# A change to a kernel

A Trainium2 kernel in raw Bass. Each change is traced through the code before it is run; then its result is given, and at the end why.

## The inputs

From the reference program:

~~~python
D_MODEL = 1024
BATCH = 1
SEQ = 512
DEPTH = 1
D_MIX = D_MODEL
D_LRU = D_MIX // 2
D_CONV = D_MIX - D_LRU
LRU_HEADS = 8
LRU_HEAD_DIM = D_LRU // LRU_HEADS
LRU_CONV_WIDTH = 4
LRU_C = 8.0
LRU_A_MIN = 0.9
LRU_A_MAX = 0.999
CONV_GROUPS = 8
CONV_GROUP_DIM = D_CONV // CONV_GROUPS
CONF_KERNEL = 31
PEER_HEADS = 8
PEER_N_KEYS = 128
PEER_N_EXPERTS = PEER_N_KEYS ** 2
PEER_D_QUERY = 256
PEER_HALF = PEER_D_QUERY // 2
PEER_TOPK = 16
PEER_BLOCK = 128
EPS = 1e-6
DEPTH_2 = 2
N_A_LAYERS = (DEPTH_2 + 1) // 2
N_B_LAYERS = DEPTH_2 - N_A_LAYERS
HEAD_DIM = 64
N_HEADS = D_MODEL // HEAD_DIM
N_KV = 4
GQA_R = N_HEADS // N_KV
KV_DIM = N_KV * HEAD_DIM
NUM_BUCKETS = 32
MAX_DISTANCE = 2048
CMP_BLOCK = 32
CMP_STRIDE = 16
CMP_HIDDEN = 256
SEL_BLOCK = 64
SEL_TOPN = 8
SEL_Q_CHUNK = 16
FORCE_BONUS = 100.0
WIN = 256
BAND_BLOCK = 128
DILATIONS = ((128, 1), (512, 4), (2048, 16))
N_DIL = len(DILATIONS)
FFN_HIDDEN = -(-8 * D_MODEL // (3 * 256)) * 256
RMS_EPS = 1e-6
def setup_inputs(seed=0):
    out = dict(first_inputs(seed))
    for name, value in second_inputs(seed + 1).items():
        if name != "x":
            out[name + "_2"] = value
    return out
def setup_inputs(seed=0):
    import zlib
    import numpy as np
    out = dict(_drawn_inputs(seed))
    spreads = {}
    factors = {'lru_b_rg': 6.112,
     'lru_b_ig': 5.395,
     'beta_lru': 2.999,
     'beta_conv': 2.772,
     'a_b_gate_2': 3.275,
     'a_pe_k_2': 8.0,
     'kv_norm_2': 4.103}
    for name, (base, spread) in spreads.items():
        noise = np.random.default_rng([zlib.crc32(name.encode()), seed]).standard_normal(out[name].shape)
        drawn = base * np.exp(spread * noise) if base else spread * noise
        out[name] = __import__('jax').numpy.asarray(drawn.astype(out[name].dtype))
    for name, factor in factors.items():
        out[name] = (out[name] * factor).astype(out[name].dtype)
    return out
~~~

## The kernel

This version passes the check below. Parts that the changes do not touch are left out, as marked.

~~~python
from contextlib import ExitStack
import numpy as np
import concourse.bass as bass
from concourse import mybir
P = 128
ALU = mybir.AluOpType
ACT = mybir.ActivationFunctionType
F32 = mybir.dt.float32
F32R = mybir.dt.float32r
I32 = mybir.dt.int32
U32 = mybir.dt.uint32
AX_X = mybir.AxisListType.X
T = 512
TT = T // P
D = 1024
DK = D // P
# ... lines 17 to 20 left out
PH, NKEY, TOPK = 8, 128, 16
SLOTS = PH * TOPK
HP = 2 * PH
NH, DH, NKV = 16, 64, 4
GR = NH // NKV
FK = 2816 // P
NBUCKET = 32
NCMP = (T - 32) // 16 + 1
CMP_POS = 32
# ... lines 30 to 38 left out
CMP_LEN, CMP_COLS = 62, 55
# ... lines 40 to 48 left out
for _name, _n in (("mix_g", DK), ("lru_w", LRU_TAPS * LK), ("lru_b", LK), ("b_rg", 2 * LK), ("b_ig", 2 * LK),
                  ("lam", 2 * LK), ("conf_w", CONF_TAPS * LK), ("conf_b", LK), ("conf_g", LK), ("conf_nb", LK),
                  ("beta_lru", LK), ("beta_conv", LK), ("ffn_g", DK), ("fin1_g", DK), ("a_mix_g", DK),
                  ("b_mix_g", DK), ("a_ffn_g", DK), ("b_ffn_g", DK), ("kv_g", DK), ("fin2_g", DK)):
# ... lines 53 to 55 left out
RING = 4
STREAM = (("w_in", 16, DK), ("w_out", 8, DK), ("w_q", 16, DK), ("a_in", 20, DK), ("a_out", 8, DK),
          ("a_up", 44, DK), ("a_down", 16, 11), ("kv", 12, DK), ("b_q", 24, DK), ("b_out", 8, DK),
          ("b_up", 44, DK), ("b_down", 16, 11))
FIRST_UNIT, FIRST_TILE = {}, {}
_u = _o = 0
for _name, _n, _k in STREAM:
    FIRST_UNIT[_name], FIRST_TILE[_name] = _u, _o
    _u += _n
    _o += _n // 2 if _k == 11 else _n
# ... lines 66 to 72 stand in the diff
         ("kv", DK), ("b_mix", DK), ("b_ffn", DK), ("fin2", DK))
STATS = [x for x, _ in NORMS if x != "b_mix"]
NORM_TILES = sum(x for _, x in NORMS)
SPLIT = (("a_in", "a_mix"), ("a_up", "a_ffn"), ("a_down", None), ("kv", "kv"), ("b_q", "b_mix"),
         ("b_up", "b_ffn"), ("b_down", None))
def spread(ap, n):
    return ap.unsqueeze(len(ap.shape)).broadcast_to(list(ap.shape) + [n])
class Steps:
    def __init__(self, eng, sem):
        self.eng, self.sem, self.base, self.k = eng, sem, 0, 0
    def do(self, ins):
        ins.then_inc(self.sem, 1)
        self.k += 1
    def settle(self, apart=None):
        self.eng.wait_ge(self.sem, self.base + self.k)
# ... lines 88 to 95 left out
        self.before = self.s.base, self.s.k
# ... lines 97 to 104 left out
def program(nc, t):
    with ExitStack() as ctx:
        def sb(name, shape, dtype=F32):
            return ctx.enter_context(nc.sbuf_tensor(name, shape, dtype))
        def sem(name):
            return ctx.enter_context(nc.semaphore(name))
        ps = ctx.enter_context(nc.psum_tensor("ps", [P, 8, 512], F32))
# ... lines 112 to 116 left out
        rstd = sb("rstd", [P, T])
        std = sb("std", [P, T])
        ring = sb("ring", [P, RING, 11 * P])
# ... lines 120 to 123 left out
        tcmp = sb("tcmp", [P, NH, CMP_COLS])
        arena_at = nc.sbuf_base
        arena = sb("arena", [P, ARENA])
        rows_dram = nc.dram_tensor("bias_rows", (NH, ROWLEN), F32).ap()
        ident = consts[:, 0:P]
# ... lines 129 to 137 left out
            def take(self, *shape):
                size = int(np.prod(shape))
                ap = arena[:, self.at:self.at + size]
                self.at += size
                assert self.at <= ARENA, self.at
                names = "abcd"[:len(shape)]
                if len(shape) > 1:
                    ap = ap.rearrange(f"p ({' '.join(names)}) -> p {' '.join(names)}",
                                      **dict(zip(names[:-1], shape[:-1])))
                return ap
        class Pieces:
            def __init__(self, parts):
                self.parts = parts
            def __getitem__(self, at):
                _, x, cols = at
# ... lines 153 to 155 left out
        def bank(b):
            return ps[:, b, :]
        m = Region()
        xpad = m.take(LK, T + LRU_TAPS - 1)
        gpad = m.take(LK, T + CONF_TAPS - 1)
        sigb = m.take(LK, T)
        gelug = m.take(LK, T)
        xc = m.take(LK, T)
        cacc = m.take(LK, T)
        gw = m.take(4 * LK, P)
        rgate = m.take(2, LK, T)
        igate = m.take(2, LK, T)
        tanh_la = m.take(2, LK, T)
        wrk = m.take(2, LK, T)
        lamw = m.take(6, 2 * LK)
        onehot = tanh_la.rearrange("p a b c -> p (a b c)")[:, 0:ROWLEN]
# ... lines 172 to 200 stand in the diff
        hg = a.take(2, 2, 2, 2 * NCMP)
        kcmp = a.take(2, NCMP)
        vcmp = a.take(256)
        gateA = a.take(TT, 3 * NH)
        w2 = a.take(2, 2, DH)
        pe2 = a.take(2, CMP_POS)
        wg = a.take(DK, 3 * NH)
        after = a.at
        w1 = a.take(2, CMP_POS // 2, 256)
        cin = a.take(2, NKV, NCMP * 16)
        a2 = Region(after)
        pA, ptA = a2.take(3, 2 * 928), a2.take(2, 16 * P)
        mxA, denA, invA = a2.take(3, 2, 3), a2.take(3, 2, 3), a2.take(3, 2, 3)
        assert max(a.at, a2.at) <= ARENA - 4 * 11 * P
# ... lines 215 to 222 left out
        at = [arena_at + 4 * f.at + 4 * x for x in (0, FK * T)] + [arena_at + 4 * (ARENA - 11 * P * x) for x in (4, 2)]
# ... lines 224 to 233 left out
        x_in, vec_in, const_in, gw_in, onehot_in, rel_in = (sem(x) for x in (
            "x_in", "vec_in", "const_in", "gw_in", "onehot_in", "rel_in"))
        w_landed = [sem(f"w_landed{j}") for j in range(RING)]
        unit_done = sem("unit_done")
        tile_drained = sem("tile_drained")
        split_hi, split_lo = sem("split_hi"), sem("split_lo")
        n_split_hi, n_split_lo = sem("n_split_hi"), sem("n_split_lo")
        gated_ready, hid_hi_ready, hid_ready = sem("gated_ready"), sem("hid_hi_ready"), sem("hid_ready")
        sq_ready, ms_ready, std_ready, n_ready = sem("sq_ready"), sem("ms_ready"), sem("std_ready"), sem("n_ready")
        dve_step, act_step = sem("dve_step"), sem("act_step")
        rel_neg, row_ready, row_copied, rows_stored = sem("rel_neg"), sem("row_ready"), sem("row_copied"), sem("rows_stored")
        gw_zero, pads, gb_in = sem("gw_zero"), sem("pads"), sem("gb_in")
        sigb_ready, glu_ready, xpad_ready, gelug_ready, xc_ready = (sem(x) for x in (
            "sigb_ready", "glu_ready", "xpad_ready", "gelug_ready", "xc_ready"))
        gates_ready, gates_read, a_ready, w_ready, root_ready = (sem(x) for x in (
            "gates_ready", "gates_read", "a_ready", "w_ready", "root_ready"))
        lam_in, lam_e, lam_u, lam_ln, lam_c = (sem(x) for x in ("lam_in", "lam_e", "lam_u", "lam_ln", "lam_c"))
        ylru_ready, conv_ready, mean_ready, cen_ready, censq_ready, var_ready, cstd_ready, cn_ready, yconv_ready = (
            sem(x) for x in ("ylru_ready", "conv_ready", "mean_ready", "cen_ready", "censq_ready", "var_ready",
                             "cstd_ready", "cn_ready", "yconv_ready"))
        out_done = sem("out_done")
        def wait_tile(eng, o):
            eng.wait_ge(tile_drained, o - 3)
# ... lines 257 to 270 left out
        def norm_root(act, name):
            act.wait_ge(ms_ready, norm_index[name] + 1)
            act.activation(std[:, :], bank(4), ACT.Sqrt, bias=eps).then_inc(std_ready, 1)
        def norm_mean(pe, name, ones):
            for k in range(dict(NORMS)[name]):
                pe.wait_ge(sq_ready, squared[name] + k + 1)
                mm = pe.matmul(bank(4), ones, sq[:, k, :], start=k == 0, stop=k == dict(NORMS)[name] - 1)
            mm.then_inc(ms_ready, 1)
# ... lines 279 to 281 left out
        def norm_scale(dve, step, name, src, gain, dst, again=False, split=False):
            if not again:
                dve.wait_ge(std_ready, norm_index[name] + 1)
                step.do(dve.reciprocal(rstd[:, :], std[:, :]))
                step.settle()
            for k in range(len(src)):
                dve.scalar_tensor_tensor(out=dst[k], in0=src[k], scalar=col(gain, k), in1=rstd[:, :],
                                         op0=ALU.mult, op1=ALU.mult).then_inc(n_ready, 1)
                if split and k >= 2:
                    split_rest(dve, name, k - 2)
            if split:
                for k in range(len(src) - 2, len(src)):
# ... lines 294 to 321 stand in the diff
                body(i)
        split_units, split_tiles = {}, {}
        for name, norm in SPLIT:
            split_units[name] = sum(u for x, u, _ in STREAM if x in split_units)
            if norm:
                split_tiles[norm] = DK * len(split_tiles)
        def split_rests(pool, name):
            _, units, kt = next(s for s in STREAM if s[0] == name)
            with pool.Fori(0, units // RING) as i:
                for j in range(RING):
                    pool.wait_ge(split_hi, split_units[name] + RING * i + j + 1)
                    pool.tensor_tensor(w_lo[:, j % 2, 0:kt * P], ring[:, j, 0:kt * P], w_hi[:, j % 2, 0:kt * P],
                                       ALU.subtract).then_inc(split_lo, 1)
        def act_stage(act, name, norm, *drains):
            _, units, kt = next(s for s in STREAM if s[0] == name)
            u0, rounds = FIRST_UNIT[name], units // RING
            def hi(i, no):
                j = no % RING
                act.wait_ge(w_landed[j], 16 * (u0 // RING + 1 + i + no // RING))
                act.wait_ge(unit_done, u0 + RING * i + no - 1)
                act.copy(w_hi[:, j % 2, 0:kt * P], ring[:, j, 0:kt * P]).then_inc(split_hi, 1)
            def body(i, drain, last=False):
                for j in range(RING):
                    if not last or j + 2 < RING:
                        hi(i, j + 2)
                    if drain:
                        drain(i, j)
# ... lines 349 to 352 left out
            ends = [x for x, _ in drains[1:]] + [rounds - 1]
            for (start, drain), end in zip(drains, ends):
                with act.Fori(start, end) as i:
                    body(i, drain)
            body(rounds - 1, drain, last=True)
        def split_input(act, norm):
            for k in range(DK):
                act.wait_ge(n_ready, norm_tiles[norm] + k + 1)
                act.copy(n_hi[:, k, :], n[:, k, :]).then_inc(n_split_hi, 1)
        def stream_split(pe, name, hi, lo):
            _, units, kt = next(s for s in STREAM if s[0] == name)
            o0, c0, two = FIRST_TILE[name], split_units[name], kt == 11
            with pe.Fori(0, units // RING) as i:
                for j in range(RING):
                    if two and j % 2 == 0:
                        pe.wait_ge(tile_drained, o0 + 2 * i + j // 2 - 1)
                    elif not two:
                        wait_tile(pe, o0 + RING * i + j)
                    pe.wait_ge(split_lo, c0 + RING * i + j + 1)
                    for k in range(kt):
                        x, cols = k + kt * (j % 2) if two else k, slice(k * P, (k + 1) * P)
                        for part, (w, r) in enumerate(((w_hi, hi), (w_hi, lo), (w_lo, hi))):
                            mm = pe.matmul(bank(j // 2 if two else j), w[:, j % 2, cols], r[:, x, :],
                                           start=k == 0 and part == 0 and not (two and j % 2),
                                           stop=k == kt - 1 and part == 2 and not (two and not j % 2))
                    mm.then_inc(unit_done, 1)
        def unit_full(eng, name, i, j):
            eng.wait_ge(unit_done, FIRST_UNIT[name] + RING * i + j + 1)
        def add_residual(dve, name):
            kt = next(s for s in STREAM if s[0] == name)[2]
            per, tiles = (2, 2) if kt == 11 else (1, RING)
            with dve.Fori(0, DK // tiles) as i:
                for j in range(tiles):
                    unit_full(dve, name, i, per * j + per - 1)
                    tile = h[:, bass.ds(tiles * i + j, 1), :].rearrange("p a t -> p (a t)")
                    dve.tensor_tensor(tile, bank(j), tile, ALU.add).then_inc(tile_drained, 1)
        def residual_ready(eng, name):
            return lambda k: eng.wait_ge(tile_drained, FIRST_TILE[name] + k + 1)
        def group_std(c):
            return sq[:, LK + c, :]
# ... lines 393 to 441 stand in the diff
            def turn_sum(tt):
                for q in range(2):
                    pe.wait_ge(acc_ready, 2 * tt + q + 1)
# ... lines 445 to 454 stand in the diff
            norm_mean(pe, "fin1", ones_d)
        def peer_act(act):
            norm_squares(act, "ffn", hs, residual_ready(act, "w_out"))
            norm_root(act, "ffn")
# ... lines 459 to 475 stand in the diff
                for q in range(2):
# ... lines 477 to 493 stand in the diff
            for p in range(2):
                step.do(dve.max(topv[:, p, 0:8], scur[:, p, :]))
            step.settle(apart)
            yield
            for p in range(2):
# ... lines 499 to 508 left out
            step.do(dve.tensor_tensor(cand, spread(topv[:, 0, :], TOPK),
# ... lines 510 to 538 left out
            step.do(dve.tensor_reduce(pick, hot, AX_X, ALU.add))
            step.settle()
            dve.scalar_tensor_tensor(out=expert_id[:, tt, TOPK * i:TOPK * i + TOPK],
# ... lines 542 to 546 left out
        def gates(dve, step, tt, i):
            dve.wait_ge(ex_done, tt * ROUNDS + i + 1)
            step.do(dve.tensor_reduce(sm[:, 0:1], ex, AX_X, ALU.add))
            step.settle()
            step.do(dve.reciprocal(sm[:, 1:2], sm[:, 0:1]))
            step.settle()
# ... lines 553 to 583 stand in the diff
                    part = h[:, 4 * q:4 * q + 4, P * tt:P * tt + P]
# ... lines 585 to 597 stand in the diff
            weights(dve, ALL_GROUPS - 1)
            add_sum(TT - 1)
            norm_scale(dve, step, "fin1", hs, "fin1_g", hs)
        def peer_pool(pool):
# ... lines 602 to 619 stand in the diff
            x = "ab".index(l)
            norm_mean(pe, f"{l}_ffn", ones_d)
            pe.wait_ge(n_split_lo, split_tiles[f"{l}_ffn"] + DK)
            stream_split(pe, f"{l}_up", n_hi, n_lo)
            pe.wait_ge(tile_drained, FIRST_TILE[f"{l}_up"] + 2 * FK)
            pe.wait_ge(hid_ready, FK * (x + 1))
            stream_split(pe, f"{l}_down", hid_hi, hid_lo)
        def swiglu_act(act, l):
            act.wait_ge(unit_done, FIRST_UNIT[f"{l}_out"] + DK)
            norm_squares(act, f"{l}_ffn", hs, residual_ready(act, f"{l}_out"))
            norm_root(act, f"{l}_ffn")
            o0 = FIRST_TILE[f"{l}_up"]
            def silus(i, j):
                if j % 2 == 0:
                    unit_full(act, f"{l}_up", i, j)
                    act.wait_ge(tile_drained, o0 + 4 * i + j - 2)
                    act.activation(silu[:, j // 2, :], bank(j), ACT.Silu).then_inc(silu_ready[l], 1)
            act_stage(act, f"{l}_up", f"{l}_ffn", (0, silus))
            act_stage(act, f"{l}_down", None, (0, None))
        def swiglu_dve(dve, step, l):
            x = "ab".index(l)
            norm_scale(dve, step, f"{l}_ffn", hs, f"{l}_ffn_g", ns, split=True)
            with dve.Fori(0, FK // 2) as i:
                for pr in range(2):
# ... lines 644 to 646 left out
                    dve.tensor_tensor(gated[:, pr, :], silu[:, pr, :], bank(2 * pr + 1), ALU.mult).then_inc(tile_drained, 2)
                    hi, lo = (y[:, bass.ds(2 * i + pr, 1), :].rearrange("p a t -> p (a t)") for y in (hid_hi, hid_lo))
                    dve.wait_ge(tile_drained, FIRST_TILE[f"{l}_up"] + 4 * i + 2 * pr + 2)
# ... lines 650 to 662 left out
        for L in (LA, LB):
            (L.scores_ready, L.bank_read, L.max_ready, L.exp_done, L.inv_ready, L.scaled, L.scaled_rest, L.turned,
             L.pt_copied, L.last_copied, L.pv_done, L.o_drained) = (sem(f"{x}_{L.name}") for x in (
# ... lines 666 to 735 left out
        def attn_pe(pe, L):
            bank_of = {}
            def scores(s):
                for x, (name, half) in enumerate(PE_ORDER[L.name]):
                    b = branches(L, s, half)[name]
                    if s:
                        pe.wait_ge(L.bank_read, PER * (s - 1) + READS_BEFORE[L.name][x])
                    if (name, half) == (0, 0):
                        pe.wait_ge(L.scores_ready, PER * s + 2)
                    pe.matmul(b.scores, b.q, b.keys, start=True, stop=True).then_inc(L.scores_ready, 1)
            def turn(s):
                for c, chunk in enumerate(turn_chunks(L, s)):
# ... lines 748 to 755 left out
                    for x, (_, (at, width, _)) in enumerate(chunk):
                        tr = pe.transpose(ps[0:width, 4 + no % 2, P * x:P * x + P], L.p[:, s % 3, at:at + width], ident)
                    tr.then_inc(L.turned, 1)
            def values(s):
# ... lines 760 to 766 left out
                order, _ = turn_list(L, s)
                sides = [[(x, b) for x, (half, b) in enumerate(order) if half == side] for side in range(2)]
                for y in range(len(sides[0])):
                    for half in range(2):
                        x, (_, width, v) = sides[half][y]
                        mm = pe.matmul(ps[64 * half:64 * half + 64, out_bank(L, it), P * qt:P * qt + P], v,
# ... lines 773 to 784 left out
        def copy_chunk(copy, L, s, c, done):
# ... lines 786 to 788 left out
            if full:
                ins = copy(dst[:, 0:P * full], src[:, 0:P * full])
            if full < len(chunk):
                w = chunk[-1][1][1]
                ins = copy(dst[0:w, P * full:P * len(chunk)], src[0:w, P * full:P * len(chunk)])
            ins.then_inc(done, 1)
        def attn_dve(dve, step, L):
# ... lines 796 to 836 left out
            def scale(s):
# ... lines 838 to 844 left out
                else:
                    pr = L.p[:, s % 3, 0:sum(b.width for b in sides[0].values())]
                    ins = dve.tensor_scalar(pr, pr, L.inv[:, s % 3, 0:1], None, ALU.mult)
# ... lines 848 to 859 left out
        def attn_act(act, L):
            A = L is LA
            def exponentials(s):
# ... lines 863 to 867 left out
                for half in range(2):
                    if not A:
                        n_all = sum(b.width for b in sides[half].values())
                        pr = L.p[:, s % 3, 1280 * half:1280 * half + n_all]
                        ins = act.activation(pr, pr, ACT.Exp, bias=L.mx[:, s % 3, half, 3:4], scale=-1.0,
# ... lines 873 to 875 left out
                    for b in sides[half].values():
                        pr = L.p[:, s % 3, b.at:b.at + b.width]
                        ins = act.activation(pr, pr, ACT.Exp, bias=L.mx[:, s % 3, half, b.slot:b.slot + 1], scale=-1.0,
# ... lines 879 to 897 left out
        def attn_pool(pool, L):
            for s in range(STEPS):
                pool.wait_ge(L.inv_ready, s + 1)
                side = branches(L, s, 1)
                if L is LA:
                    for b in (side["win"], side["cmp"]):
                        pr = L.p[:, s % 3, b.at:b.at + b.width]
                        ins = pool.tensor_scalar(pr, pr, L.inv[:, s % 3, 1, b.slot:b.slot + 1], None, ALU.mult)
                else:
                    pr = L.p[:, s % 3, 1280:1280 + side[0].width + side[1].width]
                    ins = pool.tensor_scalar(pr, pr, L.inv[:, s % 3, 1:2], None, ALU.mult)
# ... lines 909 to 924 left out
        wg_in, w1_in, w2_in, pe_in, tcmp_in = (sem(x) for x in ("wg_in", "w1_in", "w2_in", "pe_in", "tcmp_in"))
# ... lines 926 to 929 left out
        def turn_values(pe, src, first, groups, turned, copied):
            for q in range(2 * groups):
                x, tp = divmod(q, 2)
                if q >= 2:
                    pe.wait_ge(copied, q - 1)
                for j in range(4):
                    tt, gp = 2 * tp + j // 2, j % 2
                    tr = pe.transpose(ps[:, 6 + q % 2, P * j:P * j + P], src[:, first[x] + gp, P * tt:P * tt + P], ident)
                tr.then_inc(turned, 1)
        def copy_values(dve, dst, groups, turned, copied):
            for q in range(2 * groups):
                x, tp = divmod(q, 2)
# ... lines 942 to 952 left out
        def layer_a_pe(pe):
# ... lines 954 to 956 left out
            for tt in range(TT):
                for k in range(DK):
                    mm = pe.matmul(ps[:, 5, 48 * tt:48 * tt + 48], n[:, k, P * tt:P * tt + P], wg[:, k, :],
# ... lines 960 to 966 left out
            for kv in range(2):
                pe.wait_ge(cin_ready, kv + 1)
                for tile in range(2):
                    for p in range(CMP_POS // 2):
                        mm = pe.matmul(ps[:, 2 * kv + tile, 0:NKV * NCMP], w1[:, kv, p, P * tile:P * tile + P],
# ... lines 972 to 980 left out
            for g in range(NKV):
                u, half = divmod(g, 2)
                for tile in range(2):
                    mm = pe.matmul(ps[0:NCMP, 5, 64 * g:64 * g + 64], hg[:, 1, tile, half, NCMP * u:NCMP * u + NCMP],
# ... lines 985 to 994 left out
        def layer_a_act(act):
            norm_squares(act, "a_mix", hs, lambda k: act.wait_ge(n_ready, norm_tiles["fin1"] + k + 1))
            act.wait_ge(n_ready, norm_tiles["fin1"] + DK)
# ... lines 998 to 1007 left out
            act.copy(kcmp, ps[:, 4, 0:62]).then_inc(cmp_copied, 1)
            act.copy(vcmp[0:NCMP, :], ps[0:NCMP, 5, 0:256]).then_inc(cmp_copied, 1)
            attn_act(act, LA)
        def layer_a_dve(dve, step):
# ... lines 1012 to 1015 left out
            dve.wait_ge(pe_in, 16)
            dve.wait_ge(tile_drained, FIRST_TILE["a_in"] + 12)
            for kv in range(2):
                for g in range(NKV):
                    rows = slice(64 * (g % 2), 64 * (g % 2) + 64)
                    for ab in range(2):
                        ins = dve.tensor_tensor(
                            cin[64 * ab:64 * ab + 64, kv, 2 * (g % 2) + g // 2, :].rearrange("p (b c) -> p b c", c=16),
                            proj[rows, 8 + 2 * kv + g // 2, 16 * ab:16 * ab + 16 * NCMP].rearrange("p (b c) -> p b c", c=16),
                            pe2[rows, kv, 16 * ab:16 * ab + 16].unsqueeze(1).broadcast_to([64, NCMP, 16]), ALU.add)
                ins.then_inc(cin_ready, 1)
            dve.wait_ge(gb_in, 16)
            dve.tensor_tensor(gateA, ps[:, 5, 0:TT * 48].rearrange("p (a b) -> p a b", a=TT),
                              gate_bias[:, :].unsqueeze(1).broadcast_to([P, TT, 48]), ALU.add).then_inc(gl_biased, 1)
            copy_values(dve, vtok, 2, vt_turned, vt_copied)
            dve.wait_ge(gate_flipped, 1)
            step.do(dve.tensor_copy(gateA.rearrange("p a b -> p (a b)"), ps[:, 7, 0:TT * 48]))
            step.settle()
            dve.wait_ge(tcmp_in, 128)
            attn_dve(dve, step, LA)
            add_residual(dve, "a_out")
        def layer_a_pool(pool):
            pool.wait_ge(rows_stored, 16)
            for x in range(8):
                src = bass.AP(tensor=rows_dram.tensor, offset=ROW_AT["cmp"] + x,
                              ap=[[CMP_LEN, 16], [ROWLEN, NH], [1, CMP_COLS]])
                pool.dma_start(tcmp[16 * x:16 * x + 16, :, :], src).then_inc(tcmp_in, 16)
            pool.wait_ge(peer_added, 2 * TT)
            pool.dma_start(wg, t["a_gate"]).then_inc(wg_in, 16)
            pool.dma_start(pe2, t["pe"]).then_inc(pe_in, 16)
            pool.dma_start(w2, t["w2"]).then_inc(w2_in, 16)
            pool.dma_start(w1, t["w1"]).then_inc(w1_in, 16)
            split_rests(pool, "a_in")
            pool.wait_ge(tile_drained, FIRST_TILE["a_in"] + 8)
            pool.wait_ge(hc_ready, 4)
            attn_pool(pool, LA)
        def layer_a_sp(sp):
            sp.wait_ge(unit_done, FIRST_UNIT["a_in"] + 20)
            attn_tables(sp, LA)
        def layer_b_pe(pe):
            norm_mean(pe, "kv", ones_d)
            pe.wait_ge(n_split_lo, split_tiles["kv"] + DK)
            stream_split(pe, "kv", n_hi, n_lo)
            pe.wait_ge(tile_drained, FIRST_TILE["kv"] + 12)
            turn_values(pe, kvB, (6, 8, 10), 3, vt_turned_b, vt_copied_b)
            pe.wait_ge(n_split_lo, split_tiles["b_mix"] + DK)
            stream_split(pe, "b_q", n_hi, n_lo)
            pe.wait_ge(tile_drained, FIRST_TILE["b_q"] + 24)
# ... lines 1064 to 1073 left out
        def layer_b_dve(dve, step):
            norm_scale(dve, step, "kv", hs, "kv_g", ns, split=True)
            dve.wait_ge(unit_done, FIRST_UNIT["kv"] + 12)
# ... lines 1077 to 1080 left out
        def layer_b_pool(pool):
            split_rests(pool, "kv")
            split_rests(pool, "b_q")
            pool.wait_ge(tile_drained, FIRST_TILE["b_q"] + 24)
            attn_pool(pool, LB)
        def layer_b_sp(sp):
            sp.wait_ge(tile_drained, FIRST_TILE["b_down"] - 2 * FK - DK)
            attn_tables(sp, LB)
        @block.sync
        def _(sp):
# ... lines 1091 to 1117 left out
        def _(pe):
# ... lines 1119 to 1161 left out
        def _(act):
# ... lines 1163 to 1360 left out
def units(w, order=None):
# ... lines 1362 to 1453 left out
~~~

## The check

Each version is built for the chip and then run in the instruction-level simulator with its race detector on. The run must end, and the outputs must be finite and agree with the reference within bounds. A version can fail by a data race, a semaphore race, a deadlock, NaN or inf, wrong values, a read of memory that it has not written, or a refusal by the build. The simulator fills memory that was never written with NaN and refuses most reads of bytes that still belong to an earlier tile.

## Change 1, to the kernel above

~~~diff
--- before.py
+++ after.py
@@ -66,7 +66,9 @@
 ARENA = 32000
 PAIR = 2
 GROUPS = TOPK // PAIR
-ROWRING = 6
+EARLY_PAIRS, ALL_PAIRS = 4, 7
+EARLY_GROUPS = 44
+DIAGS = 4
 NROWCHUNK = -(-ROWLEN // 512)
 NCONST = 5 * P + TOPK + 1
 NORMS = (("mix", DK), ("conv", LK), ("lru", LK), ("ffn", DK), ("fin1", DK), ("a_mix", DK), ("a_ffn", DK),
@@ -172,29 +174,29 @@
         rowbuf = wrk.rearrange("p a b c -> p (a b c)")[:, 0:ROWLEN]
         relb = m.take(NH)
         e = Region()
-        qT = e.take(HP, T)
-        uv_low = qT.rearrange("p a b -> p (a b)").rearrange("p (s d) -> p s d", s=4)
+        low = e.take(4, 2 * D)
+        qT = low[:, 3, :].rearrange("p (a b) -> p a b", b=T)
         skT = e.take(HP, NKEY)
         s_all = e.take(TT, HP * NKEY)
-        uv_mid = e.take(3, 2 * D)
-        uv_high = n[:, :, :].rearrange("p a b -> p (a b)").rearrange("p (s d) -> p s d", s=2)
-        uv_ring = ring[:, :, :].rearrange("p a b -> p (a b)")[:, 0:4 * D].rearrange("p (s d) -> p s d", s=2)
-        uvrow = [(uv_mid[:, 0, :], uv_mid[:, 1, :]), (uv_mid[:, 2, :], skT.rearrange("p a b -> p (a b)")),
-                 (uv_high[:, 0, :], uv_high[:, 1, :]), (uv_low[:, 0, :], uv_low[:, 1, :]),
-                 (uv_low[:, 2, :], uv_low[:, 3, :]), (uv_ring[:, 0, :], uv_ring[:, 1, :])]
+        mid = e.take(5, 2 * D)
+        high = n[:, :, :].rearrange("p a b -> p (a b)").rearrange("p (s d) -> p s d", s=2)
+        last = ring[:, :, :].rearrange("p a b -> p (a b)")[:, 0:4 * D].rearrange("p (s d) -> p s d", s=2)
+        uvrow = [(low[:, 0, :], low[:, 1, :]), (low[:, 2, :], mid[:, 0, :]), (mid[:, 1, :], mid[:, 2, :]),
+                 (mid[:, 3, :], mid[:, 4, :]), (skT.rearrange("p a b -> p (a b)"), low[:, 3, :]),
+                 (high[:, 0, :], high[:, 1, :]), (last[:, 0, :], last[:, 1, :])]
         ntok = sq[:, :, :].rearrange("p a b -> p (a b)").rearrange("p (s d) -> p s d", s=TT)
-        acc = e.take(D)
-        diag = e.take(ROWRING, PAIR, P)
+        acc = [rstd[:, :], std[:, :]]
+        diag = e.take(DIAGS, PAIR, P)
         scur, swork = e.take(2, NKEY), e.take(2, NKEY)
         cand, cwork = e.take(TOPK, TOPK), e.take(TOPK * TOPK)
-        hot = e.take(2, TOPK, TOPK)
+        hot = arena[:, e.at - 2 * TOPK * TOPK:e.at].rearrange("p (a b c) -> p a b c", a=2, b=TOPK)
         topv, topi, topif = e.take(2, TOPK), e.take(2, TOPK).bitcast(U32), e.take(2, TOPK)
         bestv, pos = e.take(TOPK), e.take(TOPK).bitcast(U32)
         posab, posf = e.take(2, TOPK).bitcast(U32), e.take(2, TOPK)
         pick, ex, sm = e.take(2, TOPK), e.take(TOPK), e.take(4)
         expert_id = e.take(TT, SLOTS).bitcast(I32)
-        gate = e.take(TT, SLOTS)
-        dots, gel = e.take(ROWRING, PAIR), e.take(ROWRING, PAIR)
+        gate = tcmp[:, :, :].rearrange("p a b -> p (a b)")[:, 0:TT * SLOTS].rearrange("p (a b) -> p a b", a=TT)
+        dots, gel = e.take(ALL_PAIRS, PAIR), e.take(ALL_PAIRS, PAIR)
         a = Region()
         proj = a.take(20, T)
         vtok = a.take(2, TT, 256)
@@ -294,28 +296,17 @@
                     split_rest(dve, name, k)
         hs = [h[:, k, :] for k in range(DK)]
         ns = [n[:, k, :] for k in range(DK)]
-        def stream(pe, name, rhs, after=None):
+        def stream(pe, name, rhs):
             _, units, kt = next(s for s in STREAM if s[0] == name)
             u0, o0 = FIRST_UNIT[name], FIRST_TILE[name]
-            two = kt == 11
             def body(i, first=False):
                 for j in range(RING):
-                    o = o0 + 2 * i + j // 2 if two else o0 + RING * i + j
-                    if two and j % 2 == 0:
-                        pe.wait_ge(tile_drained, o - 1)
-                    elif not two and not first:
-                        wait_tile(pe, o)
+                    if not first:
+                        wait_tile(pe, o0 + RING * i + j)
                     pe.wait_ge(w_landed[j], 16 * (u0 // RING + 1 + i))
                     for k in range(kt):
-                        mm = pe.matmul(bank(j // 2 if two else j), ring[:, j, k * P:(k + 1) * P],
-                                       rhs[k + kt * (j % 2) if two else k],
-                                       start=k == 0 and not (two and j % 2), stop=k == kt - 1 and not (two and not j % 2))
+                        mm = pe.matmul(bank(j), ring[:, j, k * P:(k + 1) * P], rhs[k], start=k == 0, stop=k == kt - 1)
                     mm.then_inc(unit_done, 1)
-            if after:
-                for i in range(units // RING):
-                    body(i)
-                    after(i)
-                return
             if u0 == 0:
                 body(0, first=True)
             with pe.Fori(1 if u0 == 0 else 0, units // RING) as i:
@@ -393,49 +384,75 @@
         tok_turned, tok_copied, ntok_ready, sk_in, scores_full, scores_drained = (sem(x) for x in (
             "tok_turned", "tok_copied", "ntok_ready", "sk_in", "scores_full", "scores_drained"))
         ex_ready, ex_done, ids_ready = (sem(x) for x in ("ex_ready", "ex_done", "ids_ready"))
-        uv_landed = [sem(f"uv_landed{p}") for p in range(ROWRING)]
+        uv_landed = [sem(f"uv_landed{p}") for p in range(ALL_PAIRS)]
         dots_ready, gel_ready, diag_ready, uv_used = (sem(x) for x in ("dots_ready", "gel_ready", "diag_ready", "uv_used"))
         acc_full, acc_ready = sem("acc_full"), sem("acc_ready")
         acc_turned, peer_added = sem("acc_turned"), sem("peer_added")
         ROUNDS = PH
         TILE_GROUPS = ROUNDS * GROUPS
         ALL_GROUPS = TT * TILE_GROUPS
+        HEADS_FIRST = 3
+        HEADS_LATE = PH - HEADS_FIRST
+        QU, QO = FIRST_UNIT["w_q"], FIRST_TILE["w_q"]
         def place_of(no):
             tt, x = divmod(no, TILE_GROUPS)
             return tt, x * PAIR
-        def landings(no):
-            return 16 * PAIR * (no // ROWRING + 1)
+        def pair_of(no):
+            return no % EARLY_PAIRS if no < EARLY_GROUPS else (no - EARLY_GROUPS + EARLY_PAIRS) % ALL_PAIRS
+        last_use, landings = {}, []
+        for no in range(ALL_GROUPS):
+            before = last_use.get(pair_of(no))
+            last_use[pair_of(no)] = no
+            landings.append((before, 1 if before is None else landings[before][1] + 1))
         def peer_pe(pe):
             norm_mean(pe, "ffn", ones_d)
             pe.wait_ge(n_ready, norm_tiles["ffn"] + DK)
-            for q in range(2 * TT):
-                if q >= 2:
-                    pe.wait_ge(tok_copied, q - 1)
-                for j in range(4):
-                    tr = pe.transpose(ps[:, 5 + q % 2, P * j:P * j + P], n[:, 4 * (q % 2) + j, P * (q // 2):P * (q // 2) + P],
-                                      ident)
-                tr.then_inc(tok_turned, 1)
-            pe.wait_ge(sk_in, 16)
-            pe.wait_ge(tok_copied, 2 * TT)
-            def scores(i):
-                pe.wait_ge(tile_drained, FIRST_TILE["w_q"] + RING * (i + 1))
-                for tt in range(TT):
-                    if i:
-                        pe.wait_ge(scores_drained, TT * (i - 1) + tt + 1)
+            def queries(hd, x, parts):
+                u = 2 * hd + x
+                if parts[0] == 0:
+                    pe.wait_ge(tile_drained, QO + u - 1)
+                    pe.wait_ge(w_landed[u % RING], 16 * ((QU + u) // RING + 1))
+                for k in parts:
+                    mm = pe.matmul(bank(2 + x), ring[:, u % RING, k * P:(k + 1) * P], ns[k], start=k == 0, stop=k == DK - 1)
+                if parts[-1] == DK - 1:
+                    mm.then_inc(unit_done, 1)
+            def scores(hd):
+                pe.wait_ge(tile_drained, QO + 2 * hd + 2)
+                if hd == 0:
+                    pe.wait_ge(sk_in, 16)
+                else:
+                    pe.wait_ge(scores_drained, 2 * hd)
+                for tp in range(2):
+                    for tt in (2 * tp, 2 * tp + 1):
+                        for x in range(2):
+                            mm = pe.matmul(ps[:, 4 + tp, 256 * (tt % 2) + P * x:256 * (tt % 2) + P * x + P],
+                                           qT[:, (2 * hd + x) % 4, P * tt:P * tt + P], skT[:, 2 * hd + x, :],
+                                           start=True, stop=True)
+                    mm.then_inc(scores_full, 1)
+            def turn_tokens():
+                for q in range(2 * TT):
+                    if q >= 2:
+                        pe.wait_ge(tok_copied, q - 1)
                     for j in range(4):
-                        mm = pe.matmul(ps[:, 4 + tt, P * j:P * j + P], qT[:, 4 * i + j, P * tt:P * tt + P],
-                                       skT[:, 4 * i + j, :], start=True, stop=True)
-                    mm.then_inc(scores_full, 1)
-            stream(pe, "w_q", ns, after=scores)
-            pe.wait_ge(scores_drained, 4 * TT)
+                        tr = pe.transpose(ps[:, 6 + q % 2, P * j:P * j + P],
+                                          n[:, 4 * (q % 2) + j, P * (q // 2):P * (q // 2) + P], ident)
+                    tr.then_inc(tok_turned, 1)
+            for hd in range(HEADS_FIRST):
+                for x in range(2):
+                    queries(hd, x, range(DK))
+                scores(hd)
+                if hd == 0:
+                    turn_tokens()
             def weighted_rows(no):
-                (tt, slot), p = place_of(no), no % ROWRING
+                (tt, slot), p = place_of(no), pair_of(no)
                 if slot == 0 and tt >= 2:
                     pe.wait_ge(acc_ready, 2 * (tt - 1))
+                if slot == 0 and tt == 1:
+                    pe.wait_ge(tile_drained, QO + 16)
                 pe.wait_ge(diag_ready, no + 1)
                 for r in range(PAIR):
                     for q in range(2):
-                        mm = pe.matmul(bank(2 * (tt % 2) + q), diag[:, p, r, :],
+                        mm = pe.matmul(bank(2 * (tt % 2) + q), diag[:, no % DIAGS, r, :],
                                        uvrow[p][r][:, D + 512 * q:D + 512 * q + 512],
                                        start=slot + r == 0, stop=slot + r == SLOTS - 1)
                 mm.then_inc(uv_used, 1)
@@ -445,10 +462,15 @@
                     if tt:
                         pe.wait_ge(peer_added, 2 * (tt - 1) + q + 1)
                     for j in range(4):
-                        tr = pe.transpose(ps[:, 5 + q, P * j:P * j + P], acc[:, P * (4 * q + j):P * (4 * q + j) + P], ident)
+                        tr = pe.transpose(ps[:, 5 + q, P * j:P * j + P], acc[q][:, P * j:P * j + P], ident)
                     tr.then_inc(acc_turned, 1)
             for no in range(ALL_GROUPS):
                 weighted_rows(no)
+                hd, g = divmod(no, GROUPS)
+                if hd < HEADS_LATE and g < 4:
+                    queries(HEADS_FIRST + hd, g // 2, range(4 * (g % 2), 4 * (g % 2) + 4))
+                if hd < HEADS_LATE and g == 5:
+                    scores(HEADS_FIRST + hd)
                 if no >= TILE_GROUPS and no % TILE_GROUPS == 5:
                     turn_sum(no // TILE_GROUPS - 1)
             turn_sum(TT - 1)
@@ -459,17 +481,29 @@
             def exps(i):
                 act.wait_ge(ex_ready, i + 1)
                 act.activation(ex, ex, ACT.Exp).then_inc(ex_done, 1)
-            with act.Fori(0, HP // RING) as i:
-                for j in range(RING):
-                    unit_full(act, "w_q", i, j)
-                    act.copy(qT[:, bass.ds(RING * i + j, 1), :], bank(j)).then_inc(tile_drained, 1)
-                for tt in range(TT):
-                    act.wait_ge(scores_full, TT * i + tt + 1)
-                    act.copy(s_all[:, tt, bass.ds(512 * i, 512)], bank(4 + tt)).then_inc(scores_drained, 1)
-                for x in range(2):
-                    exps(2 * i + x)
+            def keep_queries(hd, x):
+                u = 2 * hd + x
+                act.wait_ge(unit_done, QU + u + 1)
+                if hd >= 2:
+                    act.wait_ge(scores_full, 2 * (hd - 1))
+                act.copy(qT[:, u % 4, :], bank(2 + x)).then_inc(tile_drained, 1)
+            def keep_scores(hd):
+                for tp in range(2):
+                    act.wait_ge(scores_full, 2 * hd + tp + 1)
+                    act.copy(s_all[:, 2 * tp:2 * tp + 2, 256 * hd:256 * hd + 256],
+                             bank(4 + tp).rearrange("p (a b) -> p a b", a=2)).then_inc(scores_drained, 1)
+            for hd in range(HEADS_FIRST):
+                keep_queries(hd, 0)
+                if hd:
+                    exps(hd - 1)
+                keep_queries(hd, 1)
+                keep_scores(hd)
+                if hd == 0:
+                    for q in range(2 * TT):
+                        act.wait_ge(tok_turned, q + 1)
+                        act.copy(ntok[:, q // 2, 512 * (q % 2):512 * (q % 2) + 512], bank(6 + q % 2)).then_inc(tok_copied, 1)
             def gelu(no):
-                p = no % ROWRING
+                p = pair_of(no)
                 act.wait_ge(dots_ready, no + 1)
                 act.activation(gel[:, p, :], dots[:, p, :], ACT.Gelu_apprx_tanh).then_inc(gel_ready, 1)
             def keep_sum(tt):
@@ -477,17 +511,23 @@
                     act.wait_ge(uv_used, TILE_GROUPS * (tt + 1))
                     if tt:
                         act.wait_ge(acc_turned, 2 * tt)
-                    act.copy(acc[:, 512 * q:512 * q + 512], bank(2 * (tt % 2) + q)).then_inc(acc_ready, 1)
+                    act.copy(acc[q], bank(2 * (tt % 2) + q)).then_inc(acc_ready, 1)
             for no in range(ALL_GROUPS):
                 gelu(no)
-                if no < ALL_GROUPS - TILE_GROUPS and no % GROUPS == 4:
-                    exps(no // GROUPS + ROUNDS)
+                hd, g = divmod(no, GROUPS)
+                if hd < HEADS_LATE and g in (3, 5):
+                    keep_queries(HEADS_FIRST + hd, (g - 3) // 2)
+                if hd < HEADS_LATE and g == 7:
+                    keep_scores(HEADS_FIRST + hd)
+                if hd + 2 < TT * ROUNDS and g == 4:
+                    exps(hd + 2)
                 if no >= TILE_GROUPS and no % TILE_GROUPS == 3:
                     keep_sum(no // TILE_GROUPS - 1)
             keep_sum(TT - 1)
             norm_squares(act, "fin1", hs, lambda k: act.wait_ge(peer_added, 2 * TT))
             norm_root(act, "fin1")
         def retrieve(dve, step, tt, i):
+            dve.wait_ge(scores_drained, 2 * (i + 1) if tt == 0 else 2 * PH)
             step.do(dve.tensor_copy(scur.rearrange("p a b -> p (a b)"),
                                     s_all[:, tt, 2 * NKEY * i:2 * NKEY * i + 2 * NKEY]))
             step.settle(apart)
@@ -553,31 +593,28 @@
             step.do(dve.tensor_scalar(gate[:, tt, TOPK * i:TOPK * i + TOPK], ex, sm[:, 1:2], None, ALU.mult))
             step.settle(apart)
         def dot_products(dve, no):
-            (tt, _), p = place_of(no), no % ROWRING
-            dve.wait_ge(uv_landed[p], landings(no))
+            (tt, _), p = place_of(no), pair_of(no)
+            dve.wait_ge(uv_landed[p], 16 * PAIR * landings[no][1])
             for r in range(PAIR):
                 u = uvrow[p][r][:, 0:D]
                 ins = dve.tensor_tensor_reduce(out=u, in0=u, in1=ntok[:, tt, :], scale=1.0, scalar=0.0, op0=ALU.mult,
                                                op1=ALU.add, accum_out=dots[:, p, r:r + 1])
             ins.then_inc(dots_ready, 1)
         def weights(dve, no):
-            (tt, slot), p = place_of(no), no % ROWRING
+            (tt, slot), p = place_of(no), pair_of(no)
             dve.wait_ge(gel_ready, no + 1)
+            if no >= DIAGS:
+                dve.wait_ge(uv_used, no - DIAGS + 1)
             for r in range(PAIR):
-                ins = dve.tensor_scalar(diag[:, p, r, :], ident, gel[:, p, r:r + 1], gate[:, tt, slot + r:slot + r + 1],
+                ins = dve.tensor_scalar(diag[:, no % DIAGS, r, :], ident, gel[:, p, r:r + 1], gate[:, tt, slot + r:slot + r + 1],
                                         ALU.mult, ALU.mult)
             ins.then_inc(diag_ready, 1)
         def peer_dve(dve, step):
             norm_scale(dve, step, "ffn", hs, "ffn_g", ns)
-            for q in range(2 * TT):
-                dve.wait_ge(tok_turned, q + 1)
-                dve.tensor_copy(ntok[:, q // 2, 512 * (q % 2):512 * (q % 2) + 512], bank(5 + q % 2)).then_inc(tok_copied, 1)
-            for i in range(ROUNDS // 2):
-                dve.wait_ge(scores_drained, TT * i + 1)
-                for x in range(2):
-                    for _ in retrieve(dve, step, 0, 2 * i + x):
-                        pass
-            dve.wait_ge(scores_drained, 4 * TT)
+            for i in range(2):
+                for _ in retrieve(dve, step, 0, i):
+                    pass
+            dve.wait_ge(tok_copied, 2 * TT)
             def add_sum(tt):
                 for q in range(2):
                     dve.wait_ge(acc_turned, 2 * tt + q + 1)
@@ -585,13 +622,13 @@
                     dve.tensor_tensor(part, ps[:, 5 + q, :].rearrange("p (a b) -> p a b", a=4), part,
                                       ALU.add).then_inc(peer_added, 1)
             for no in range(ALL_GROUPS):
-                tt, i, g = no // TILE_GROUPS, no // GROUPS % ROUNDS, no % GROUPS
+                tt, hd, g = no // TILE_GROUPS, no // GROUPS, no % GROUPS
                 dot_products(dve, no)
                 if no:
                     weights(dve, no - 1)
-                if tt < TT - 1:
+                if hd + 2 < TT * ROUNDS:
                     if g == 0:
-                        parts = retrieve(dve, step, tt + 1, i)
+                        parts = retrieve(dve, step, *divmod(hd + 2, ROUNDS))
                     next(parts)
                 if tt and no % TILE_GROUPS == 7:
                     add_sum(tt - 1)
@@ -602,18 +639,19 @@
             pool.wait_ge(n_ready, norm_tiles["lru"] + LK)
             pool.dma_start(skT, t["sub_keys"]).then_inc(sk_in, 16)
             def gather(no):
-                (tt, slot), p = place_of(no), no % ROWRING
-                if no >= ROWRING:
-                    pool.wait_ge(uv_used, no - ROWRING + 1)
+                (tt, slot), p = place_of(no), pair_of(no)
+                if landings[no][0] is not None:
+                    pool.wait_ge(uv_used, landings[no][0] + 1)
+                elif p >= EARLY_PAIRS:
+                    pool.wait_ge(scores_full, 2 * PH)
+                    pool.wait_ge(tok_turned, 2 * TT)
                 if no % GROUPS == 0:
                     pool.wait_ge(ids_ready, no // GROUPS + 1)
                 for r in range(PAIR):
                     pool.indirect_dma_start(uvrow[p][r], None, t["peer_uv"],
                                             bass.IndirectOffsetOnAxis(ap=expert_id[:, tt, slot + r:slot + r + 1], axis=0)
                                             ).then_inc(uv_landed[p], 16)
-            gather(0)
-            pool.wait_ge(scores_drained, 4 * TT)
-            for no in range(1, ALL_GROUPS):
+            for no in range(ALL_GROUPS):
                 gather(no)
         silu_ready = {x: sem(f"silu_ready_{x}") for x in "ab"}
         def swiglu_pe(pe, l):
~~~

### Trace

1. The diff, hunk by hunk.
- Constants: `ROWRING` goes; `EARLY_PAIRS, ALL_PAIRS = 4, 7`, `EARLY_GROUPS = 44` and `DIAGS = 4` come.
- Region `e`: `qT` becomes a four-slot ring in `low[:, 3, :]`; `mid` has five rows; seven row pairs. `acc` becomes `rstd` and `std`, `hot` overlays `cand`/`cwork`, and `gate` moves into `tcmp`.
- `stream`: the `after` and two-unit paths go.
- PE: `queries` uses banks 2-3, `scores` banks 4-5, token turns banks 6-7. Five heads are interleaved with the weighted rows.
- ACT: `keep_queries`, `keep_scores`, token copies, and new `exps` positions.
- DVE: `retrieve` waits on `scores_drained`; `weights` waits on `uv_used`; retrieval runs two heads ahead.
- Pool: `gather` waits on the previous user of its pair.

2. Does region `e` fit? Columns: low 8192, skT 2048 (10240), s_all 8192 (18432), mid 10240 (28672), diag 4·2·128 = 1024 (29696), scur and swork 512 (30208), cand and cwork 512 (30720), topv/topi/topif 96, bestv/pos 32, posab/posf 64, pick/ex/sm 52 (30964), expert_id 512 (31476), dots and gel 28 (31504). The limit is 32000 columns, or 128000 bytes, and the use is 126016 bytes. `skT` still starts at column 8192, so its DMA targets the same bytes as before. `gate` needs 512 of tcmp's 16·55 = 880 columns. Space closes.

3. Is `hot` over `cand`/`cwork` safe? `e.at` is then 30720, so `hot` covers exactly those 512 columns. Its writer and the last reads of `cand` are in omitted lines, so this stays open and is not counted.

4. Does the pair schedule hold together? `pair_of(0..43)` = no % 4. Group 44 gives (0+4)%7 = 4, 45 gives 5, 46 gives 6, and 47 gives 0, whose previous user is group 40. For 47, `pool.wait_ge(uv_used, landings[no][0] + 1)` waits for 41. Pair 4 covers skT and the query ring, pair 5 covers `n`, pair 6 the weight ring. Their first gathers wait `scores_full` 16 and `tok_turned` 8. The last scores (head 7) are issued at no = 37, after all query matmuls. Matmuls complete in program order, so `n`, skT, qT and ring are no longer being read. Ordered.

5. Query banks and slots. For u = 0, the wait is `tile_drained` QO-1; for u = 2, QO+1, meaning bank 2 was drained. `keep_queries(2, x)` waits `scores_full` 2, so head 0's slots are free. Head 7 is the last: unit 15, wait QO+14, slot 3. Weighted rows of tile 0 use banks 0-1. Tile 1 uses banks 2-3 and waits `tile_drained` QO+16, closing both. Tile 2 waits `acc_ready` 2 before banks 0-1. `turn_sum` first uses bank 5 at no = 69, after DVE's work following `scores_drained` 16.

6. Can the early part lock? PE issues queries(0), scores(0), then the token turns. ACT does keep_queries(0, 0/1), keep_scores(0), then eight token copies, so PE's `tok_copied` waits are met. DVE's first head needs `ex_done` 1; ACT reaches `exps(0)` after `keep_queries(1, 0)`, which depends on PE alone. `exps(1)` is likewise after `keep_queries(2, 0)`. No cycle there.

7. Can the interleaved part lock? At no = 3 ACT drains unit 6, which PE finished after weighted_rows(1). At no = 5 it drains unit 7, finished after weighted_rows(3). PE scores head 3 after weighted_rows(5), which needs `weights(5)`, issued by DVE at no = 6. ACT keeps it at no = 7. DVE needs it first at no = 8, for `retrieve(0, 3)`: wait `scores_drained` 8. Its dots for 7 precede that, so ACT reaches keep_scores(3). A middle trip, hd = 4, is the same shape with scores head 7. `exps(hd + 2)` at g = 4 reaches index 31 at hd = 29. Counts match 32 retrievals.

8. Diagonals: `weights(4)` waits `uv_used` 1 for slot 0, and `weights(255)` waits 252. `dots` and `gel` are per pair; a new dot waits for its gather, which waited `uv_used` of the pair's last group. Closed.

9. `acc` in `rstd` and `std`: the ffn norm's read of `std` and uses of `rstd` precede the peer work. The fin1 `norm_root` writes `std` after `peer_added` 8, which follows all `acc_turned` increments and hence PE's reads. Closed.

10. `gate` in `tcmp`: who else writes tcmp? `layer_a_pool` does: `pool.wait_ge(rows_stored, 16)`, then eight DMAs `pool.dma_start(tcmp[16 * x:16 * x + 16, :, :], src)`. Only afterwards comes `pool.wait_ge(peer_added, 2 * TT)`. The former `gate` was in the arena, so those DMAs could run early. The body of the Pool program is omitted, but this stage cannot precede `peer_pool`: its `peer_added` wait would hold back the gathers that produce that count.

11. How far has the peer work got when Pool reaches those DMAs? The last gather is 255: pair (211+4)%7 = 5, previous user 248, wait `uv_used` 249. Group 255's `ids_ready` wait is already passed for its head. After issuing it, Pool goes on. So `uv_used` >= 249 means groups 0..248 are multiplied; `weights(249)` to `weights(255)` may still be due. `weights(255)` cannot even begin before group 255's rows have landed and its gelu ran.

12. Do the bytes meet? `weights` reads `gate[:, tt, slot + r:slot + r + 1]`. For no = 255, tt = 3 and slot = 126, giving tcmp columns 510 and 511. The DMAs write all 880 columns of every partition. Does `rows_stored` order them? It marks the bias rows' store to DRAM, staged in the mixer's `rowbuf`; nothing in that increment follows the peer weights. Does queue order help? The Trainium skill's DMA page states that two DMAs through the same engine are not ordered, and the gather's completion would still not cover a later DVE read. No printed wait on `diag_ready`, `uv_used` 256 or `peer_added` stands before the tcmp writes.

13. Weighing: all counted waits in the interleaving close, and space fits. The uncovered `hot` overlay cannot be judged. The tcmp DMA against DVE reads of `gate` in the last seven groups is unordered on every schedule, and would also replace gates by bias values if the DMA wins. The race detector is expected to report this write against the gate reads first, before a value comparison.

Verdict before the run: it fails with a data race (chance of passing: 5 in 100).

### Result

The version failed with a data race.

~~~text
RaceCondition: Single-core race (core 0)
WRITE(tcmp) without proper synchronization with prior op READ(tcmp) which is DVE instruction #3024, but this WRITE is only synchronized with DVE instructions through #3019. The current op is SDMA packets on SWDGE queue 0 (qPoolDynamic) engines 0,1,2,3,4,5,6,7,8,9,10,11,12,13,14,15 (#516 on engine 0).
Prior Instruction I-13736 : DVE TensorScalarPtr wait:S[uv_used]>=246 out=[dt.float32@arena_set+28928:[[32000, 128], [1, 128]]] in=[dt.float32@consts_set:[[657, 128], [1, 128]], dt.float32@arena_set+31502:[[32000, 128], [1, 1]], dt.float32@tcmp_set+498:[[880, 128], [1, 1]]] op0=AluOpType.mult reverse0=False op1=AluOpType.mult reverse1=False apply_transpose=False is_tensor_scalar_addr=False is_scalar_tensor_tensor=False is_tensor_tensor_scan=False negate_second_output=False 
Current Instruction I-17799 :  PL DMACopy wait:S[rows_stored]>=16 out=[dt.float32@tcmp_set:[[880, 16], [55, 16], [1, 55]]] in=[dt.float32@bias_rows_set+2811:[[62, 16], [3803, 16], [1, 55]]] queue=qPoolDynamic mode=Copy oob_is_err=True cce_op=AluOpType.bypass single_packet=False ant_dge_precooked=False  update:S[tcmp_in]+=16
~~~

## Trying a fix

Steps 10 to 12 found this. The unordered READ waits for `uv_used` 246 and takes tcmp column 498: `weights(249)`, r = 0, first of the seven late groups. The WRITE, with only `rows_stored` 16 on it, needs the later `peer_added` wait ahead of it.

~~~diff
--- before.py
+++ after.py
@@ -1075,9 +1075,9 @@
         def layer_a_pool(pool):
             pool.wait_ge(rows_stored, 16)
+            pool.wait_ge(peer_added, 2 * TT)
             for x in range(8):
                 src = bass.AP(tensor=rows_dram.tensor, offset=ROW_AT["cmp"] + x,
                               ap=[[CMP_LEN, 16], [ROWLEN, NH], [1, CMP_COLS]])
                 pool.dma_start(tcmp[16 * x:16 * x + 16, :, :], src).then_inc(tcmp_in, 16)
-            pool.wait_ge(peer_added, 2 * TT)
             pool.dma_start(wg, t["a_gate"]).then_inc(wg_in, 16)
             pool.dma_start(pe2, t["pe"]).then_inc(pe_in, 16)
~~~

DVE raises `peer_added` to 8 in `add_sum(TT - 1)`, after `weights(255)`, so every gate read precedes the tcmp writes. No peer step needs `tcmp_in`, whose total stays 128, so the moved wait closes no cycle, and the arena loads keep it. The remaining risk is a fault hidden behind this one: the `hot` overlay giving wrong values, or an omitted wait on the weight ring. Both seem unlikely. Chance of passing: 86 in 100.

The patched version passed the check.

The pass confirms that `peer_added` 8 ahead of the `tcmp` DMAs orders them after the gate reads, without a deadlock; the patched version was not run on a chip. The patch cures the fault and keeps `gate` in `tcmp`. It gives up the overlap of the fill with the last peer groups, and waits for more than the gate reads need: by the code, `diag_ready` 256 would already cover them.

## Why change 1 failed

The deciding rule comes from the message and the code's waits: a write must be ordered after earlier reads of the same bytes. In the kernel before change 1 `gate` lay in the arena, so the early DMAs did not touch it. By the printed code and the message, no wait holds the DMAs back until the last seven groups' gate reads are done, on a chip either, so bias values could replace the gates of groups 249 to 255 (not run).

The trace in hindsight. Steps 10 to 12 decided it, and they hold: the message confirms the start, group 249, of the range of uncovered groups that step 11 counted. Its addresses also agree with step 2's layout: diagonal slot 1 at 28672+256 = 28928, and `gel` for pair 6 at 31490+12 = 31502. Step 3 left the `hot` overlay open because its writer and the last reads of `cand` are in omitted lines; the patched version keeps that overlay, and its pass settles it for the check. It likewise settles the interleaving of steps 5 to 8. Step 12's statement about what raises `rows_stored`, and step 10's placement of the stage, lean partly on omitted lines. The message bears out the placement and that the `rows_stored` wait does not cover the gate reads; it does not show what raises `rows_stored`.

To carry over. When a buffer is moved into a tensor that another stage fills by DMA, work out which of its reads are covered by the waits that the issuing queue has passed before the fill, taken together. If another engine's read is not among them, the fill needs a wait that follows it.
